# A change to a kernel

A Trainium2 kernel in raw Bass. Each change is traced through the code before it is run; then its result is given, and at the end why.

## The inputs

From the reference program:

~~~python
D_MODEL = 1024
BATCH = 1
SEQ = 256
DEPTH = 2
GRID_W = 64
CTX_LEN = 256
EPS = 1e-6
N_BRANCH = 4
BRANCH_W = 512
POOL_GROUPS = 4
POOL_GC = BRANCH_W // POOL_GROUPS
POOL_WINDOWS = (2, 4, 8, 16)
DIFF_HEADS = 4
DIFF_DH = 64
DIFF_DV = BRANCH_W // DIFF_HEADS
DIFF_QBLOCK = 128
ROPE_BASE = 10000.0
SGU_GROUPS = 4
SGU_GC = BRANCH_W // SGU_GROUPS
SGU_CHUNK = 128
NA_HEADS = 8
NA_DH = BRANCH_W // NA_HEADS
NA_WIN_R = 8
NA_WIN_C = 16
N_EXPERTS = 16
EC_CAPACITY = 2
D_EXPERT = 1024
COL_SIZES = (
    DIFF_HEADS * 2 * DIFF_DH,
    BRANCH_W,
    BRANCH_W,
    BRANCH_W,
    DIFF_HEADS * 2 * DIFF_DH,
    BRANCH_W,
    BRANCH_W,
    BRANCH_W,
    BRANCH_W,
    N_BRANCH * D_MODEL,
)
KV_COLS = sum(COL_SIZES[:4])
IN_COLS = sum(COL_SIZES)
kernel_name = "hybrid_gated_branch_dit_block"
_drawn_inputs = setup_inputs
def setup_inputs(seed: int = 0) -> dict:
    key = jax.random.key(seed)
    ks = jax.random.split(key, 24)
    nrm = lambda k, shape, s: jax.random.normal(k, shape, jnp.float32) * s
    D, L, E, F = D_MODEL, DEPTH, N_EXPERTS, D_EXPERT
    return {
        'x': nrm(ks[0], (BATCH, SEQ, D), 1.0),
        'c': nrm(ks[1], (BATCH, D), 1.0),
        'ctx': nrm(ks[2], (BATCH, CTX_LEN, D), 1.0),
        'c_ctx': nrm(ks[3], (D,), 1.0),
        'w_mod': nrm(ks[4], (L, D, 6 * D), 0.5 * D ** -0.5),
        'b_mod': nrm(ks[5], (L, 6 * D), 0.02),
        'norm1_g': 1.0 + nrm(ks[6], (L, D), 0.02),
        'norm2_g': 1.0 + nrm(ks[7], (L, D), 0.02),
        'w_in': nrm(ks[8], (L, D, IN_COLS), D ** -0.5),
        'pool_w': nrm(ks[9], (L, POOL_GROUPS, POOL_GC, POOL_GC), POOL_GC ** -0.5),
        'pool_scale': 1.0 + nrm(ks[10], (L, BRANCH_W), 0.1),
        'diff_lambda': nrm(ks[11], (L, 4, DIFF_DH), 0.1),
        'diff_subln_g': 1.0 + nrm(ks[12], (L, DIFF_DV), 0.02),
        'sgu_norm_g': 1.0 + nrm(ks[13], (L, BRANCH_W), 0.02),
        'sgu_w': nrm(ks[14], (L, SGU_GROUPS, SGU_CHUNK, SGU_CHUNK), SGU_CHUNK ** -0.5),
        'sgu_b': 1.0 + nrm(ks[15], (L, SGU_GROUPS, SGU_CHUNK), 0.1),
        'na_rpb': nrm(ks[16], (L, NA_HEADS, 2 * NA_WIN_R - 1, 2 * NA_WIN_C - 1), 0.1),
        'w_br': nrm(ks[17], (L, N_BRANCH, BRANCH_W, D), BRANCH_W ** -0.5),
        'w_out': nrm(ks[18], (L, D, D), D ** -0.5),
        'router_w': nrm(ks[19], (L, D, E), D ** -0.5),
        'moe_w1': nrm(ks[20], (L, E, D, F), D ** -0.5),
        'moe_w3': nrm(ks[21], (L, E, D, F), D ** -0.5),
        'moe_w2': nrm(ks[22], (L, E, F, D), F ** -0.5),
        'final_g': 1.0 + nrm(ks[23], (D,), 0.02),
    }
def setup_inputs(seed=0):
    import zlib
    import numpy as np
    out = dict(_drawn_inputs(seed))
    spreads = {}
    factors = {'norm1_g': 5.33,
     'norm2_g': 5.848,
     'diff_lambda': 3.451,
     'diff_subln_g': 8.0,
     'sgu_norm_g': 8.0,
     'sgu_b': 3.22,
     'na_rpb': 8.0,
     'final_g': 2.908}
    for name, (base, spread) in spreads.items():
        noise = np.random.default_rng([zlib.crc32(name.encode()), seed]).standard_normal(out[name].shape)
        drawn = base * np.exp(spread * noise) if base else spread * noise
        out[name] = __import__('jax').numpy.asarray(drawn.astype(out[name].dtype))
    for name, factor in factors.items():
        out[name] = (out[name] * factor).astype(out[name].dtype)
    return out
~~~

## The kernel

This version passes the check below. Parts that the changes do not touch are left out, as marked.

~~~python
import math
from contextlib import ExitStack
import numpy as np
import concourse.bass as bass
from concourse import mybir
D = 1024
T = 256
L = 2
GRID_W = 64
NBR = 4
E = 16
CAP = 2 * T // E
# ... lines 13 to 16 left out
KD = D // 128
# ... lines 18 to 24 left out
GROUPS = [("su", "f", 3584), ("sv", "t", 4096), ("pz", "f", 3072), ("dk", "f", 0), ("dv", "t", 512),
# ... lines 26 to 31 left out
NC_ALL = NW + NBR * KD + KD
MERGE_ORDER = (0, 2, 1, 3)
C_ID, C_SELC = 0, 128
# ... lines 35 to 77 left out
        self.sem, self.per_layer = sem, per_layer
    def at(self, layer, count):
        return self.sem, sum(self.per_layer[:layer]) + count
def streams(l):
    return 2 if l < L - 1 else 1
def by_engine(units):
    n = {"act": 0, "dve": 0}
    for u in units:
# ... lines 86 to 88 left out
    return units, n
def w_units(l):
    units, later, nw, na, nt = [], [], 0, 0, 0
    for i, (name, kind, col) in enumerate(GROUPS):
        wide = name in KV or streams(l) == 2
        tiles = 4 if wide else 2
        for ch in range(4):
            q = 4 * i + ch
            if kind == "f":
                units.append(dict(kind="w", name=name, ch=ch, q=q, tokens=2 * T if wide else T, bank=nw % 4,
                                  by="act" if name == "su" or q % 2 else "dve"))
                nw += 1
            else:
                units.append(dict(kind="part", name=name, ch=ch, q=q, banks=[(nw + m) % 4 for m in range(tiles)]))
                if ch == 3:
                    for m in range(tiles):
                        nt += m < tiles - 1
                        units.append(dict(kind="tile", name=name, m=m, q=q, bank=(nw + m) % 4, last=m == tiles - 1,
                                          sums=nt, by="act" if name == "sv" or m % 2 else "dve"))
                    nw += tiles
            for u in later:
                units.append(dict(u, bank=4 + na % 4))
# ... lines 111 to 118 left out
    units += [dict(u, bank=4 + (na + n) % 4) for n, u in enumerate(later)]
    return by_engine(units)
def splits_here(u):
    return u["kind"] == "w" or (u["kind"] == "part" and u["ch"] < 3) or (u["kind"] == "tile" and u["last"])
# ... lines 123 to 127 left out
def tr_units(l):
    blocks = attention_blocks(l)
    nb = len(blocks)
    units = []
    for i in range(attention_slots(l)):
        if i >= 7 and (i - 7) % 4 == 0 and (i - 7) // 4 < nb // 8:
            units.append(dict(kind="o", g=(i - 7) // 4, by="act", slot=i))
        if 0 <= i - 1 < nb:
            units.append(dict(kind="p", b=i - 1, a=0, by="act", slot=i))
            if blocks[i - 1][0] == "na":
                units.append(dict(kind="p", b=i - 1, a=1, by="dve", slot=i))
    for t, u in enumerate(units):
        u["t"] = t
    return by_engine(units)
# ... lines 142 to 173 left out
def build(nc, A, out):
# ... lines 175 to 180 left out
    with ctx:
# ... lines 182 to 216 left out
        with ExitStack() as mixers:
            wr = sb("wr", [128, 2, 2, 1024], f32r, mixers)
            hTr = sb("hTr", [128, 2, KD, 2 * T], f32r, mixers)
# ... lines 220 to 222 left out
        PS = ctx.enter_context(nc.psum_tensor("PS", [128, 8, 512], f32))
# ... lines 224 to 265 left out
        ident = cst[:, C_ID:C_ID + 128]
# ... lines 267 to 281 left out
        at = work[:, 4:6, :]
# ... lines 283 to 294 left out
        consts_loaded = counter("consts_loaded")
# ... lines 296 to 308 left out
        scale_cols = counter("scale_cols")
# ... lines 310 to 320 left out
        NN = [2 * n for _, _, n in norms]
        sq_done = signal("sq_done", *NN)
        mean_done = signal("mean_done", norms[0][2], 0, norms[2][2], 0, 2)
        rstd_done = signal("rstd_done", *[n for _, _, n in norms[:4]], 2)
# ... lines 325 to 329 left out
        h_lo = signal("h_lo", 8, 8)
        w_hi = signal("w_hi", NC_ALL, NC_ALL)
        w_lo = signal("w_lo", NC_ALL, NC_ALL)
        chunk_sum = signal("chunk_sum", NC_ALL - 2, NC_ALL - 2)
        rw_scaled = signal("rw_scaled", 1, 1)
        WU = [w_units(l) for l in range(L)]
        aux_sum = signal("aux_sum", *[sum(u["kind"] in AUX for u in us) for us, _ in WU])
        tile_sum = signal("tile_sum", *[max(u.get("sums", 0) for u in us) for us, _ in WU])
        w_act = signal("w_act", *[n["act"] for _, n in WU])
        w_dve = signal("w_dve", *[n["dve"] for _, n in WU])
        dve_step = counter("dve_step")
# ... lines 341 to 355 left out
        tr_made = signal("tr_made", *[len(u) for u, _ in TU])
        at_act = signal("at_act", *[n["act"] for _, n in TU])
        at_dve = signal("at_dve", *[n["dve"] for _, n in TU])
# ... lines 359 to 464 left out
        for l in range(L):
            for q in range(NW + 2):
                item("chunk", l, q, w_lo.at(l, q + 1))
            done = MOD0 if l == 0 else 0
            for u in MERGE[l]:
                for m_, k in u["mod"][:-1]:
                    mod_item(l, done + m_, k)
                item("chunk", l, NW + u["n"] + 2, w_lo.at(l, NW + u["n"] + 3))
# ... lines 473 to 476 left out
            for k in range(2, KD):
                item("chunk", l, NW + NM + k, w_lo.at(l, NW + NM + k + 1))
# ... lines 479 to 489 left out
        def tr_banks(l):
            return [(s, kp) for s in range(2) for kp in range(4)]
        def mod_pairs(l):
            order = tr_banks(l)
            if l:
                return [(s, kp, n) for n, (s, kp) in enumerate(order)]
            return [(s, kp, order.index((s, kp))) for kp in range(4) for s in range(2)]
# ... lines 497 to 512 left out
        def last_of(units, name, kind):
            n = {"act": 0, "dve": 0}
            for u in units:
# ... lines 516 to 519 left out
        def _(sync):
# ... lines 521 to 524 left out
            def load_items(lo, hi):
                for n in range(lo, hi):
                    kind, l, idx, _ = items[n]
# ... lines 528 to 533 left out
                    elif kind == "br":
                        src = A["w_br"][l, idx]
                        dst = dst[:, 0:512]
                    elif idx < NW + NM:
# ... lines 538 to 571 left out
            for n, (kind, l, idx, _) in enumerate(items):
# ... lines 573 to 576 left out
            sync.dma_start(stay[:, :], A["stay"]).then_inc(consts_loaded, 16)
            sync.dma_start(cst[:, 0:C_FIRST], A["cst"][:, 0:C_FIRST]).then_inc(consts_loaded, 16)
# ... lines 579 to 583 left out
            sync.dma_start(cst[:, C_FIRST:], A["cst"][:, C_FIRST:]).then_inc(consts_loaded, 16)
            sync.dma_start(bm[:, :, :], A["gate_bias"][0]).then_inc(gate_bias_loaded[0], 16)
            for l in range(L):
# ... lines 587 to 594 left out
                def load_slot(i, n, first):
                    _, s, turn = e_place(l, n, first)
# ... lines 597 to 601 left out
                def load_extra(n):
# ... lines 603 to 606 left out
                    elif e == 1:
# ... lines 608 to 612 left out
                def load_last():
                    for g0 in range(0, G, 2):
                        for hh in range(2):
                            for g in (g0, g0 + 1):
                                n = 5 * G + g
                                _, s, turn = e_place(l, n, False)
# ... lines 619 to 635 left out
                for n in range(ESLOT + EXTRA[l], 6 * G):
                    load_slot(0, n, True)
                with sync.Fori(1, NP[l] - 1) as i:
                    for n in range(6 * G):
                        load_slot(i, n, False)
                for n in range(5 * G):
                    load_slot(NP[l] - 1, n, False)
                load_last()
                sync.wait_ge(extra_used, sum(EXTRA[:l + 1]))
            sync.wait_ge(e_freed[3], freed_before(L, 3))
            sync.dma_start(fin_gain, A["final_g"]).then_inc(consts_loaded, 16)
            out_v = out.rearrange("o (m p) d -> p (o m) d", p=128)
            for m in range(2):
                sync.wait_ge(fin_act, m + 1)
                sync.wait_ge(fin_dve, m + 1)
                sync.dma_start(out_v[:, m, :], fin_out[:, m * D:(m + 1) * D]).then_inc(out_stored, 16)
            sync.wait_ge(out_stored, 32)
        @block.tensor
        def _(pe):
            def mm(o, a, b, first, last):
                return nc.tensor.matmul(o, a, b, start=first, stop=last)
            def take(key):
                slot, use = item_at[key]
                pe.wait_ge(loaded[slot], 16 * (use + 1))
                return ring[:, slot, :]
            def three(o, wh, wl, ah, al, first, last, weights_move):
                if weights_move:
                    mm(o, ah, wh, first, False)
                    mm(o, ah, wl, False, False)
                    return mm(o, al, wh, False, last)
                mm(o, wh, ah, first, False)
                mm(o, wh, al, False, False)
                return mm(o, wl, ah, False, last)
            def mod_post(l, n):
                part = mod_of(l, n)[1]
                if part % 3 == 2:
                    return
                pe.wait_ge(*mod_part.at(l, n + 1))
                col = 256 + 32 * (part // 3) + 16 * (part % 3)
                turned = PS[:, 7, col:col + 16].rearrange("p (j c s) -> p c j s", j=PQ, c=2)
                for c in range(2):
                    half_row = modp[:, n % 2, c::2] if part > 2 else modp[:, n % 2, c * 128:(c + 1) * 128]
                    i = mm(turned[:, c, :, :], half_row, cst[:, C_SELC:C_SELC + 8], True, True)
                if l == 0 and n == 0:
                    i.then_inc(scale_cols, 1)
                elif part % 3 == 1 or (l == 0 and n < MOD0):
                    i.then_inc(mod_cols.sem, 1)
            def mod_chunk(l, n, k):
                if ("mod", l, KD * n + k) in item_at:
                    w = take(("mod", l, KD * n + k))
                else:
                    pe.wait_ge(late_loaded[k - NSLOT], 16 * (l + 1))
                    w = late_w[:, k - NSLOT, :]
                if k == 0:
                    if n:
                        pe.wait_ge(*mod_part.at(l, n))
                    if l == 0 and n == MOD0:
                        pe.wait_ge(*mod_ready.at(0, 1))
                    if n == (MOD0 if l == 0 else 0) + len(mod_steps(l)[0]):
                        pe.wait_ge(*mod_ready.at(l, 3 if l == 0 else 1))
                o = PS[:, mod_bank(l, n), 0:MQ]
                by_fours = w.rearrange("q (a p b c) -> q a b p c", a=2, b=2, c=2)
                for j in range(PQ):
                    if mod_of(l, n)[1] in (3, 4):
                        dst = o[32 * j:32 * j + 32, :].rearrange("q (p c) -> q p c", c=2)
                        src = by_fours[:, j // 2, j % 2, :, :]
                    else:
                        dst, src = o[32 * j:32 * j + 32, :], w[:, j * MQ:(j + 1) * MQ]
                    i = nc.tensor.matmul(dst, cond[:, k, :], src,
                                         start=(k == 0), stop=(k == KD - 1),
                                         tile_position=(0, 32 * j), skip_group_check=True)
                i.then_inc(mod_step.sem, 1)
            def transposes(l, banks):
                for s, kp in banks:
                    pe.wait_ge(*xn_ready.at(2 * l, 1 + max(tile_order(2 * l).index(2 * s + j) for j in range(2))))
                    for kk in range(2):
                        for j in range(2):
                            k = 2 * kp + kk
                            i = nc.tensor.transpose(PS[:, 4 * s + kp, kk * T + j * 128:kk * T + (j + 1) * 128],
                                                    xn[:, at_tile(2 * s + j), k * 128:(k + 1) * 128], ident)
# ... lines 716 to 741 stand in the diff
                        continue
                    if l and u["kind"] == "part" and u["q"] == 6:
                        transposes(l, tr_banks(l)[4:])
                    if u["kind"] == "part":
                        q = u["q"]
                        pe.wait_ge(*w_lo.at(l, q + 1))
                        for m, bank in enumerate(u["banks"]):
                            if u["ch"] == 0:
                                free(bank)
                            for kk in range(2):
                                k = 2 * u["ch"] + kk
                                i = three(PS[:, bank, :], wr[:, q % 2, 0, kk * 512:(kk + 1) * 512],
                                          wr[:, q % 2, 1, kk * 512:(kk + 1) * 512], hTr[:, 0, k, m * 128:(m + 1) * 128],
                                          hTr[:, 1, k, m * 128:(m + 1) * 128], k == 0, k == KD - 1, True)
                            if m == len(u["banks"]) - 1:
                                i.then_inc(chunk_sum.sem, 1)
                            elif u["ch"] == 3:
                                i.then_inc(tile_sum.sem, 1)
                        continue
# ... lines 761 to 772 stand in the diff
                                      wr[:, q % 2, 1, k * 128:(k + 1) * 128], hTr[:, 0, k, 0:u["tokens"]],
# ... lines 774 to 779 stand in the diff
                        for c in range(2):
                            i = mm(bank[:, c * T:(c + 1) * T], cst[:, C_PERM:C_PERM + 128],
                                   region[u["name"]][:, 2 * u["pair"] + c, 0:T], True, True)
                        i.then_inc(aux_sum.sem, 1)
                    elif u["kind"] == "pool":
                        g = u["g"]
                        pe.wait_ge(*pooled.at(l, g + 1))
                        mm(bank[:, 0:tok], par[:, P_POOLW + g * 128:P_POOLW + (g + 1) * 128],
                           region["pz"][:, g, 0:tok], True, True).then_inc(aux_sum.sem, 1)
                    else:
                        g = u["g"]
                        pe.wait_ge(par_loaded[l], 16)
                        pe.wait_ge(*v_norm.at(l, 2 * NS))
                        for m in range(2 * NS):
                            i = mm(bank[:, m * 128:(m + 1) * 128], region["sv"][:, m, g * 128:(g + 1) * 128],
                                   par[:, P_SGUW + g * 128:P_SGUW + (g + 1) * 128], True, True)
                        i.then_inc(aux_sum.sem, 1)
                for bank in range(4, 8):
                    free(bank)
                blocks, nb = BL[l], NB[l]
                tr, tr_n = TU[l]
                def score(b):
                    kind, s, qt, h = blocks[b]
                    q, k = (region["dq"], region["dk"]) if kind == "diff" else (region["nq"], region["nk"])
                    k0, nk = (0, 2 * T) if s == 0 else (T, T)
                    if b >= 1:
                        pe.wait_ge(*exps.at(l, b))
                    for a in range(2):
                        i = mm(PS[:, a, 0:nk], q[64 * a:64 * a + 64, h, s * T + qt * 128:s * T + (qt + 1) * 128],
                               k[64 * a:64 * a + 64, h, k0:k0 + nk], True, True)
                    i.then_inc(scores.sem, 1)
                def emptied(t):
                    if t >= 2:
                        o = tr[t - 2]
                        pe.wait_ge(*own(o, at_act, at_dve).at(l, o["nth"]))
                def turn(u):
                    b = u["b"]
                    nkt = 4 if blocks[b][1] == 0 else 2
                    pe.wait_ge(*probs.at(l, b + 1))
                    emptied(u["t"])
                    for kt in range(nkt):
                        i = nc.tensor.transpose(PS[:, 2 + u["t"] % 2, kt * 128:(kt + 1) * 128],
                                                p_t[:, b % 2, u["a"], kt * 128:(kt + 1) * 128], ident)
                    i.then_inc(tr_made.sem, 1)
                def values(b):
                    kind, s, qt, h = blocks[b]
                    nkt, m0 = (4, 0) if s == 0 else (2, 2)
                    g = b // 4
                    if b % 4 == 0 and g >= 1:
                        pe.wait_ge(*o_norm.at(l, g))
                    mine = [u for u in tr if u["kind"] == "p" and u["b"] == b]
                    for u in mine:
                        pe.wait_ge(*own(u, at_act, at_dve).at(l, u["nth"]))
                    c = slice(h * 128, (h + 1) * 128)
                    for kt in range(nkt):
                        keys = slice(kt * 128, (kt + 1) * 128)
                        if kind == "diff":
                            i = mm(PS[:, 4, c], at[:, mine[0]["t"] % 2, keys], region["dv"][:, m0 + kt, c],
                                   kt == 0, kt == nkt - 1)
                            continue
                        for u in mine:
                            f = h * 128 + u["a"] * 64
                            i = nc.tensor.matmul(PS[64 * u["a"]:64 * u["a"] + 64, 4, c], region["nv"][:, m0 + kt, f:f + 64],
                                                 at[:, u["t"] % 2, keys], start=(kt == 0), stop=(kt == nkt - 1),
                                                 tile_position=(0, 64 * u["a"]))
                    i.then_inc(pv.sem, 1)
                def turn_out(u):
                    pe.wait_ge(*o_norm.at(l, u["g"] + 1))
                    emptied(u["t"])
                    for c in range(4):
                        i = nc.tensor.transpose(PS[:, 2 + u["t"] % 2, c * 128:(c + 1) * 128],
                                                on[:, c * 128:(c + 1) * 128], ident)
                    i.then_inc(tr_made.sem, 1)
                def attention(slot):
                    if slot == 0:
                        pe.wait_ge(*w_act.at(l, counts["act"]))
                        pe.wait_ge(*w_dve.at(l, counts["dve"]))
                    for u in tr:
                        if u["slot"] == slot and u["kind"] == "o":
                            turn_out(u)
# ... lines 860 to 867 left out
                for u in MERGE[l]:
                    n, j, v = u["n"], NW + u["n"], u["v"]
                    for what, arg in unit_events(u):
                        if what == "gates":
                            if arg == 0:
                                pe.wait_ge(*w_lo.at(l, j + 1))
                                if n:
                                    pe.wait_ge(*sigs.at(l, n))
                            for k in range(arg * KD // 2, (arg + 1) * KD // 2):
                                i = three(PS[:, 5, 0:tok], wr[:, j % 2, 0, k * 128:(k + 1) * 128],
                                          wr[:, j % 2, 1, k * 128:(k + 1) * 128], hTr[:, 0, k, 0:tok],
                                          hTr[:, 1, k, 0:tok], k == 0, k == KD - 1, False)
                            if arg == 1:
                                i.then_inc(chunk_sum.sem, 1)
                        elif what == "proj":
# ... lines 883 to 890 left out
                            for k in range(4):
                                c = slice(k * 128, (k + 1) * 128)
                                if n < SPLIT:
                                    i = mm(PS[:, 6, 0:tok], br[:, c], branches[:, b, k, 0:tok], k == 0, k == 3)
                                else:
                                    i = three(PS[:, 6, 0:tok], wbr(n)[:, 0, c], wbr(n)[:, 1, c],
                                              br_hi_of[b][:, k, 0:tok], br_lo_of[b][:, k, 0:tok], k == 0, k == 3, False)
                            i.then_inc(projs.sem, 1)
                        elif what == "att":
                            attention(arg)
                        elif what == "cols":
# ... lines 902 to 907 left out
                def output(k, m):
                    j = NW + NM + k
                    for n in range(2):
                        if k == 0 and 2 * m + n == 6:
                            pe.wait_ge(*gated.at(l, NM))
                        i = three(PS[:, 2 * m + n, :], wr[:, j % 2, 0, n * 512:(n + 1) * 512],
                                  wr[:, j % 2, 1, n * 512:(n + 1) * 512], hTr[:, 0, k, m * 128:(m + 1) * 128],
                                  hTr[:, 1, k, m * 128:(m + 1) * 128], k == 0, k == KD - 1, True)
                        if k == KD - 1:
                            i.then_inc(mix_sum.sem, 1)
                        elif k < KD - 2 and m == NT[l] - 1 and n == 1:
                            i.then_inc(chunk_sum.sem, 1)
                for k in range(KD - 2):
                    pe.wait_ge(*w_lo.at(l, NW + NM + k + 1))
# ... lines 922 to 924 left out
                pe.wait_ge(*w_lo.at(l, NW + NM + KD - 1))
# ... lines 926 to 928 left out
                pe.wait_ge(*w_lo.at(l, NW + NM + KD))
# ... lines 930 to 935 left out
                def turn_rows(m):
                    pe.wait_ge(*chunk_added(l, 2 * m))
                    pe.wait_ge(*chunk_added(l, 2 * m + 1))
                    for k in range(KD):
                        i = nc.tensor.transpose(PS[:, 2 * m + k // 4, k % 4 * 128:(k % 4 + 1) * 128],
                                                paired(x[:, m, :], k), ident)
# ... lines 942 to 944 left out
                def quarters(bank, n, ms, weights, moving):
                    for k in range(KD):
                        for m in ms:
                            i = nc.tensor.matmul(PS[32 * m:32 * m + 2 * E, bank, 0:n], weights(m, k), moving(m, k),
                                                 start=(k == 0), stop=(k == KD - 1), tile_position=(0, 32 * m))
                    return i
                def keep_busy(n):
                    for _ in range(n):
                        mm(PS[:, 6, 0:256], ident, cst[:, C_COS:C_COS + 256], True, True)
# ... lines 954 to 982 left out
                for j in range(2):
                    i = nc.tensor.transpose(PS[0:NS * E, 1, j * 128:(j + 1) * 128],
                                            aff[:, j, 0:NS, :].rearrange("p a b -> p (a b)"), ident)
# ... lines 986 to 995 left out
                mm(PS[:, 3, 0:NS * E], cst[:, C_TRI:C_TRI + 128], msk[:, 0, 0:NS * E], True, True)
                mm(PS[:, 3, 32:32 + NS * E], cst[:, C_ONE:C_ONE + 128], msk[:, 0, 0:NS * E], True, False)
                mm(PS[:, 3, 32:32 + NS * E], cst[:, C_TRI:C_TRI + 128], msk[:, 1, 0:NS * E], False, True)\
# ... lines 999 to 1015 left out
                def turn_tokens(i):
                    for bk, copied in enumerate((tok_act, tok_dve)):
                        when(copied, 1, 1, i)
                        for k4 in range(4):
                            ins = nc.tensor.transpose(PS[:, 2 + bk, k4 * 128:(k4 + 1) * 128],
                                                      paired(toks, 4 * bk + k4), ident)
                        ins.then_inc(xs_made.sem, 1)
                def turn_weights(i):
                    when(selg_ready, NS, NS, i)
                    for j in range(2):
                        ins = nc.tensor.transpose(PS[:, 6, j * 128:(j + 1) * 128], selg[:, j, :], ident)
                    ins.then_inc(combT_made.sem, 1)
                def turn_hidden(i):
                    when(hid_ready, 2, 2, i)
                    for bk in range(2):
                        for k4 in range(4):
                            k = 4 * bk + k4
                            ins = nc.tensor.transpose(PS[:, bk, k4 * 128:(k4 + 1) * 128],
                                                      paired(hid, k), ident)
                        ins.then_inc(hidT_made.sem, 1)
                def expert(i, first, last, w, between=None):
                    bank, done_ = ((0, h1_sum), (2, h3_sum), (4, y_sum))[w]
                    src = xsT if w < 2 else hidT
                    n = 2 * G * w
                    for j in range(2):
# ... lines 1041 to 1043 left out
                        for two in range(0, G, 2):
                            for g in (two, two + 1):
# ... lines 1046 to 1048 left out
                                elif not halves:
                                    pe.wait_ge(e_loaded[s], i * (16 * G) + 16 * (loaded_before(l, s) + turn_ + 1))
                            for kk in range(4):
# ... lines 1052 to 1054 left out
                                for h in range(2):
                                    for g in (two, two + 1):
                                        extra, s, _ = e_place(l, n + g, first)
                                        space = espace[s] if extra is None else xspace[extra]
                                        for st in range(NS):
                                            r = st * W + g * CAP
                                            ins = nc.tensor.matmul(
                                                PS[r:r + CAP, bank + h, :], src[:, k, r:r + CAP],
# ... lines 1063 to 1069 left out
                    extra, s, _ = e_place(l, n - 1, first)
                    pe.sem_inc(e_freed[s] if extra is None else extra_used, 1)
                def combine(i, j):
                    when(combT_ready, 1, 1, i)
                    for h in range(2):
                        if j == 0:
                            when(y_ready, 2, h + 1, i)
                        elif NS == 2:
                            when(comb_x, 2 * NT[l], 2 * (h + 1), i)
                        for st in range(NS):
                            rows = slice(st * W, (st + 1) * W)
                            mm(PS[:, comb_bank(l, j, h) + st, :], combT[rows, j, :], ysb[rows, h * 512:(h + 1) * 512], True, True)\
# ... lines 1082 to 1106 left out
                if l == 0:
                    when(combT_ready, 1, 1, NP[l] - 1)
                    for j in range(2):
                        for h in range(2):
                            when(y_ready, 2, h + 1, NP[l] - 1)
                            for st in range(2):
                                rows = slice(st * W, (st + 1) * W)
                                mm(PS[:, last_bank(j, h, st), :], combT[rows, j, :], ysb[rows, h * 512:(h + 1) * 512],
# ... lines 1115 to 1120 left out
        def _(act):
            act.wait_ge(consts_loaded, 32)
# ... lines 1123 to 1125 left out
            def high(l, j):
# ... lines 1127 to 1130 left out
                if j >= 2:
                    act.wait_ge(*chunk_sum.at(l, j - 1))
                nc.scalar.activation(wr[:, j % 2, 0, :], ring[:, slot, :], ACT.Copy).then_inc(w_hi.sem, 1)
# ... lines 1134 to 1147 left out
            def part_high(l, t):
# ... lines 1149 to 1152 left out
                    s, kp, _ = mod_pairs(l)[t]
                    nc.scalar.activation(hTr[:, 0, 2 * kp:2 * kp + 2, s * T:(s + 1) * T],
                                         htmp[:, t % 4, :].rearrange("p (k t) -> p k t", k=2), ACT.Copy)\
                        .then_inc(h_hi.sem, 1)
            def part_modulated(l, t):
                    s, kp, turned = mod_pairs(l)[t]
                    act.wait_ge(*xt_ready.at(l, turned + 1))
                    if t >= 4:
                        act.wait_ge(*h_lo.at(l, t - 3))
                    for kk in range(2):
                        k = 2 * kp + kk
                        ins = nc.scalar.activation(htmp[:, t % 4, kk * T:(kk + 1) * T],
                                                   PS[:, 4 * s + kp, kk * T:(kk + 1) * T],
# ... lines 1166 to 1178 left out
            def context_step(l, q):
                if q in (0, 1):
                    squares(2 * l, l - 1, q + 2, q + 3)
                elif q in (6, 8):
                    part_modulated(l, q - 2)
                elif q in (7, 9):
# ... lines 1185 to 1187 left out
            for l in range(L):
# ... lines 1189 to 1197 left out
                units, counts = WU[l]
                n_aux = 0
                for u in units:
# ... lines 1201 to 1207 left out
                    bank = PS[:, u["bank"], :]
                    if u["kind"] == "pool":
                        g = u["g"]
                        act.wait_ge(*aux_sum.at(l, n_aux))
                        nc.scalar.activation(region["pz"][:, g, 0:tok], bank[:, 0:tok], ACT.Copy,
                                             scale=par[:, P_PSC + g:P_PSC + g + 1]).then_inc(w_act.sem, 1)
                        continue
                    if u["kind"] == "tile":
                        act.wait_ge(*(chunk_sum.at(l, u["q"] + 1) if u["last"] else tile_sum.at(l, u["sums"])))
                        o, w = region[u["name"]][:, u["m"], :], 512
                    else:
                        act.wait_ge(*chunk_sum.at(l, u["q"] + 1))
                        w = u["tokens"]
                        o = region[u["name"]][:, u["ch"], 0:w]
                    if u["name"] in ("su", "sv"):
                        nc.scalar.activation(o, bank[:, 0:w], ACT.Gelu_apprx_tanh).then_inc(w_act.sem, 1)
                    elif u["name"] == "nq":
                        nc.scalar.activation(tiles_turned(o), query_tiles(bank[:, 0:w]), ACT.Copy, scale=0.125)\
                            .then_inc(w_act.sem, 1)
                    elif u["name"] == "dq":
                        nc.scalar.activation(o, bank[:, 0:w], ACT.Copy, scale=0.125).then_inc(w_act.sem, 1)
                    else:
                        nc.scalar.activation(o, bank[:, 0:w], ACT.Copy).then_inc(w_act.sem, 1)
                blocks, nb = BL[l], NB[l]
                tr, tr_n = TU[l]
                def attention(i_):
                    for u in tr:
                        if u["slot"] == i_ and u["kind"] == "o":
                            _, s, qt, _ = blocks[4 * u["g"]]
# ... lines 1237 to 1247 left out
                    elif (i_ - 5) % 4 == 0 and 0 <= g < NG[l]:
                        _, s, qt, _ = blocks[4 * g]
# ... lines 1250 to 1297 left out
                for u in MERGE[l]:
# ... lines 1299 to 1302 left out
                    for e, (what, arg) in enumerate(unit_events(u)):
# ... lines 1304 to 1307 left out
                        elif what == "gates" and arg == 1:
                            act.wait_ge(*chunk_sum.at(l, NW + n + 1))
# ... lines 1310 to 1321 left out
                for k in range(KD):
                    act.wait_ge(*merged.at(l, NM - KD + k + 1))
                    act.wait_ge(*chunk_sum.at(l, NW + NM))
                    nc.scalar.activation(hTr[:, 0, k, 0:tok], mT[l][:, k, :], ACT.Copy, scale=0.5).then_inc(m_hi.sem, 1)
# ... lines 1326 to 1397 left out
        def _(pool):
# ... lines 1399 to 1422 left out
            for l in range(L):
# ... lines 1424 to 1443 left out
                pool.wait_ge(consts_loaded, 48)
# ... lines 1445 to 1486 left out
        def _(dve):
# ... lines 1488 to 1492 left out
            def low(l, j):
                if j >= NC_ALL:
                    return
                slot, _ = item_at["chunk", l, j]
                dve.wait_ge(*w_hi.at(l, j + 1))
                nc.vector.tensor_tensor(wr[:, j % 2, 1, :], ring[:, slot, :], wr[:, j % 2, 0, :].bitcast(f32),
                                        ALU.subtract).then_inc(w_lo.sem, 1)
# ... lines 1500 to 1538 left out
            def part_low(l, t):
                    s, kp, _ = mod_pairs(l)[t]
                    dve.wait_ge(*h_hi.at(l, t + 1))
                    nc.vector.tensor_tensor(hTr[:, 1, 2 * kp:2 * kp + 2, s * T:(s + 1) * T],
                                            htmp[:, t % 4, :].rearrange("p (k t) -> p k t", k=2),
                                            hTr[:, 0, 2 * kp:2 * kp + 2, s * T:(s + 1) * T].bitcast(f32),
                                            ALU.subtract).then_inc(h_lo.sem, 1)
            def part_modulated(l, t):
                    s, kp, turned = mod_pairs(l)[t]
                    dve.wait_ge(*xt_ready.at(l, turned + 1))
                    if t >= 4:
                        dve.wait_ge(*h_lo.at(l, t - 3))
                    for kk in range(2):
                        k = 2 * kp + kk
                        ins = nc.vector.tensor_scalar(htmp[:, t % 4, kk * T:(kk + 1) * T],
                                                      PS[:, 4 * s + kp, kk * T:(kk + 1) * T],
# ... lines 1555 to 1572 left out
            def context_step(l, q):
                if q == 2:
                    mean_square(2 * l, 1)
                elif q in (3, 4):
                    normalise(2 * l, 1, (q - 3,))
                elif q in (6, 8):
                    part_modulated(l, q - 1)
                elif q in (7, 9):
                    part_low(l, q - 3)
                    part_low(l, q - 2)
            dve.wait_ge(consts_loaded, 32)
# ... lines 1584 to 1594 left out
            for l in range(L):
# ... lines 1596 to 1618 left out
                dve.wait_ge(consts_loaded, 48)
                units, counts = WU[l]
                n_aux = 0
                sv_last = last_of(units, "sv", "tile")
                for u in units:
# ... lines 1624 to 1628 left out
                    if u.get("by") == "dve":
                        bank = PS[:, u["bank"], :]
                        if u["kind"] == "rope":
# ... lines 1632 to 1635 left out
                            step(nc.vector.tensor_tensor(turned, bank.rearrange("p (a b) -> p a b", a=2), sin2, ALU.mult))
# ... lines 1637 to 1639 left out
                        elif u["kind"] == "f":
# ... lines 1641 to 1644 left out
                            step(nc.vector.scalar_tensor_tensor(
                                out=t_.rearrange("p (m q) -> p m q", q=128),
                                in0=bank[:, 0:tok].rearrange("p (m q) -> p m q", q=128),
# ... lines 1648 to 1651 left out
                        else:
                            if u["kind"] == "tile":
                                dve.wait_ge(*(chunk_sum.at(l, u["q"] + 1) if u["last"] else tile_sum.at(l, u["sums"])))
                                o, w = region[u["name"]][:, u["m"], :], 512
                            else:
                                dve.wait_ge(*chunk_sum.at(l, u["q"] + 1))
                                w = u["tokens"]
                                o = region[u["name"]][:, u["ch"], 0:w]
                            if u["name"] == "nq":
                                nc.vector.tensor_scalar(tiles_turned(o), query_tiles(bank[:, 0:w]), 0.125, None, ALU.mult)\
                                    .then_inc(w_dve.sem, 1)
                            elif u["name"] == "dq":
                                nc.vector.tensor_scalar(o, bank[:, 0:w], 0.125, None, ALU.mult).then_inc(w_dve.sem, 1)
                            else:
                                nc.vector.tensor_copy(o, bank[:, 0:w]).then_inc(w_dve.sem, 1)
# ... lines 1667 to 1746 left out
                def projection_low(n):
                    if n >= NM:
                        return
                    slot, _ = item_at["br", l, n]
# ... lines 1751 to 1754 left out
                def merged_low(k):
                    dve.wait_ge(*m_hi.at(l, k + 1))
                    nc.vector.scalar_tensor_tensor(out=hTr[:, 1, k, 0:tok], in0=mT[l][:, k, :], scalar=0.5,
                                                   in1=hTr[:, 0, k, 0:tok].bitcast(f32), op0=ALU.mult,
                                                   op1=ALU.subtract).then_inc(m_lo.sem, 1)
                for u in MERGE[l]:
# ... lines 1761 to 1765 left out
                    for e, ((what, arg), after) in enumerate(zip(events, events[1:] + [(None, None)])):
# ... lines 1767 to 1772 left out
                        elif what == "proj":
# ... lines 1774 to 1792 left out
                        elif what == "cols":
# ... lines 1794 to 1796 left out
                        elif what == "mod":
# ... lines 1798 to 1966 left out
            dve.wait_ge(consts_loaded, 64)
# ... lines 1968 to 1978 left out
def input_blocks(w):
    rows = w.reshape(L, KD, 128, -1).transpose(0, 2, 1, 3)
    blocks = np.empty((L, NW + NBR * KD, 128, KD * 128), np.float32)
    for q in range(NW):
        _, form, c = GROUPS[q // 4]
# ... lines 1984 to 2032 left out
    d.update(w_in=input_blocks(a["w_in"]), w_br=branch_blocks(a["w_br"]), na_rpb=position_bias(a["na_rpb"]))
    d.update(par=par, stay=stay, cst=shape_constants(), gate_bias=gate_bias, final_g=np.ascontiguousarray(wide(a["final_g"])))
# ... lines 2035 to 2046 left out
~~~

## The check

Each version is built for the chip and then run in the instruction-level simulator with its race detector on. The run must end, and the outputs must be finite and agree with the reference within bounds. A version can fail by a data race, a semaphore race, a deadlock, NaN or inf, wrong values, a read of memory that it has not written, or a refusal by the build. The simulator fills memory that was never written with NaN and refuses most reads of bytes that still belong to an earlier tile.

## Change 1, to the kernel above

~~~diff
--- before.py
+++ after.py
@@ -716,26 +716,44 @@
                     i.then_inc(xt_ready.sem, 1)
             pe.wait_ge(consts_loaded, 32)
             pe.wait_ge(cond_ready, 2)
+            def keep_warm(n, bank):
+                for _ in range(n):
+                    mm(PS[:, bank, 0:128], ident, ident, True, True)
             for k in range(KD):
                 mod_chunk(0, 0, k)
-            transposes(0, tr_banks(0)[0:6])
+                if k > 2:
+                    transposes(0, tr_banks(0)[k - 3:k - 2])
             mod_chunk(0, 1, 0)
             mod_post(0, 0)
             for k in range(1, KD):
+                keep_warm(2, 5)
                 mod_chunk(0, 1, k)
+            transposes(0, tr_banks(0)[5:6])
             mod_post(0, 1)
+            keep_warm(4, 6)
             pe.wait_ge(*mod_ready.at(0, 1))
             for l in range(L):
                 NS = streams(l)
                 tok = NS * T
                 transposes(l, tr_banks(l)[6:] if l == 0 else tr_banks(l)[:4])
-                pe.wait_ge(consts_loaded, 48)
                 units, counts = WU[l]
                 held = {}
                 def free(bank):
                     if bank in held:
                         o = held[bank]
                         pe.wait_ge(*own(o, w_act, w_dve).at(l, o["nth"]))
+                def first_chunks(*us):
+                    for c, kp in ((0, 0), (0, 1), (1, 0), (0, 2), (1, 1), (0, 3), (1, 2), (1, 3)):
+                        if kp == 0:
+                            pe.wait_ge(*w_lo.at(0, c + 1))
+                        if c == 0:
+                            pe.wait_ge(*h_lo.at(0, 2 * kp + 2))
+                        for k in (2 * kp, 2 * kp + 1):
+                            i = three(PS[:, us[c]["bank"], 0:us[c]["tokens"]], wr[:, c, 0, k * 128:(k + 1) * 128],
+                                      wr[:, c, 1, k * 128:(k + 1) * 128], hTr[:, 0, k, 0:us[c]["tokens"]],
+                                      hTr[:, 1, k, 0:us[c]["tokens"]], k == 0, k == KD - 1, False)
+                        if kp == 3:
+                            i.then_inc(chunk_sum.sem, 1)
                 for u in units:
                     if u["kind"] == "tile":
                         held[u["bank"]] = u
@@ -761,12 +779,15 @@
                     free(u["bank"])
                     held[u["bank"]] = u
                     bank = PS[:, u["bank"], :]
-                    if u["kind"] == "w":
+                    if u["kind"] == "w" and l == 0 and u["q"] < 2:
+                        if u["q"] == 0:
+                            first_chunks(u, units[1])
+                    elif u["kind"] == "w":
                         q = u["q"]
                         pe.wait_ge(*w_lo.at(l, q + 1))
                         for k in range(KD):
                             if q == 0 and k % 2 == 0:
-                                pe.wait_ge(*h_lo.at(l, k + 2 if l == 0 else k // 2 + 1))
+                                pe.wait_ge(*h_lo.at(l, k // 2 + 1))
                             if l and q == 12 and k == 0:
                                 pe.wait_ge(*h_lo.at(l, 8))
                             i = three(bank[:, 0:u["tokens"]], wr[:, q % 2, 0, k * 128:(k + 1) * 128],
@@ -774,6 +795,7 @@
                                       hTr[:, 1, k, 0:u["tokens"]], k == 0, k == KD - 1, False)
                         i.then_inc(chunk_sum.sem, 1)
                     elif u["kind"] == "rope":
+                        pe.wait_ge(consts_loaded, 48)
                         for v in units:
                             if v["kind"] == "w" and v["name"] == u["name"] and v["ch"] // 2 == u["pair"]:
                                 pe.wait_ge(*own(v, w_act, w_dve).at(l, v["nth"]))
~~~

### Trace

1. Diff inventory.
 - `keep_warm(n, bank)`: new helper, fp32 128×128 matmuls of `ident` into columns 0:128 of one bank.
 - Mod chunk 0: transposes of banks 0 to 4 now follow its steps k=3..7.
 - Mod chunk 1: two warm matmuls into bank 5 before each of k=1..7. The transpose of bank 5 moves behind the chunk, and `keep_warm(4, 6)` follows `mod_post(0, 1)`.
 - PE's wait `consts_loaded, 48` moves from the layer head to each rope unit.
 - `first_chunks`: layer 0 chunks 0 and 1 interleave, touching `w_lo`, `h_lo`, `chunk_sum`, `wr`, `hTr` and two banks.
 - The `h_lo` wait in the ordinary branch loses its `l == 0` form.

2. Transpose order. `tr_banks(0)` gives (0,0)..(0,3),(1,0)..(1,3), banks 0..7. For k=3 the slice is `[0:1]`, for k=5 `[2:3]`, for k=7 `[4:5]`. Then `[5:6]`, then `[6:]`. Each bank is turned once, in the old order, so the n-th `xt_ready` increment still names the same bank. For layer 0 `turned` is `order.index((s, kp))`, which matches.

3. Could these transposes damage the open mod group? In the old code, banks 0..5 were written right after chunk 0 with no wait on `mod_part`, and stayed live through chunk 1. `mod_bank` is left out. The old order makes sense only if chunks 0 and 1 accumulate in 6 or 7. The has_written clear of a starting matmul covers only its own 2 KiB bank, per the Trainium skill's PSUM page, so groups in 6 or 7 keep their bits.

4. Do the mid-chunk waits make a cycle? At k=3, mod steps 1..4 are done and PE waits `xn_ready` for tiles 0 and 1. Up to k=6 only s=0 banks are turned. The s=1 wait comes at k=7, after the final mod step of chunk 0. A cycle would need an engine behind `xn_ready` to wait for a later step of chunk 0 before tiles 0 and 1 are normalised. The producer order and `tile_order` are not printed. The split at s=1 is consistent with a mod consumer sitting before the second pair; no printed line shows a consumer before the first. This stays a modest uncertainty.

5. Bank 5 and the warm matmuls. At k=1..7 of chunk 1, `mm(PS[:, 5, 0:128], ident, ident, True, True)` runs. Bank 5 holds nothing yet, because its transpose comes after k=7. A reader, `part_modulated` with (s,kp)=(1,1), waits `xt_ready` 6, which follows on PE. Matmuls complete in program order, so the transpose overwrites the warm data. `ident` is in `cst[:, 0:C_FIRST]`, covered by the preceding wait for 32. The fp32 operands and output are legal, and 128 columns fit one bank.

6. Delaying bank 5: does chunk 1 need something that waits for `xt_ready` 6? `mod_chunk(0, 1, 0)` waits `mod_part` 1 and `mod_post(0, 1)` waits `mod_part` 2. Modulation uses columns derived from these two posts, so its readers of `xt_ready` belong behind them. The transpose also precedes the `mod_part` 2 wait. No circle appears.

7. Bank 6 before `mod_ready`. `keep_warm(4, 6)` writes columns 0:128, where a mod sum may have stood. `mod_post(0, 1)` first waits `mod_part.at(0, 2)` and then reads `modp`, so the row has been copied out of PSUM by then. The same wait covers chunk 0's row. This assumes `mod_of(0, 1)` is not a part with `part % 3 == 2`, where the post would return early. The condition `n < MOD0` for `mod_cols` supports that both first parts are posted. The posted columns lie in bank 7, from 256 up, so ACT or DVE reading them does not meet bank 6. Bank 6's transpose comes later on PE.

8. The moved constants wait. Which PE reads precede it now? Transposes read `ident`, and w and part units read `wr` and `hTr`. The pool unit reads `par` and `region["pz"]`, and the spatial unit reads `par` after `par_loaded`. `C_PERM` is read only in rope, behind the new wait. Later uses (`C_COS`, `C_TRI`, `C_ONE`) come after layer 0's ropes. The removed wait did not count the `par` DMA. The fourth increment (`fin_gain`) is issued after all experts, so 48 can only be met by the first three.

9. `first_chunks` arguments. GROUPS[0] is `su`, form `f`. `units[0]` is q=0, bank 0; with `later` empty, `units[1]` is q=1, bank 1. `streams(0)` is 2, so both take 512 tokens, one full bank. The lines that fill `later` are left out, but `su` feeds no rope, pool or spatial matmul of its own.

10. Hand run:
 - (0,0): `w_lo` 1, `h_lo` 2, k=0,1 into bank 0.
 - (0,1): `h_lo` 4, k=2,3.
 - (1,0): `w_lo` 2, k=0,1 into bank 1.
 - (0,2): `h_lo` 6. (1,1): k=2,3.
 - (0,3): `h_lo` 8, k=6,7, stop, `chunk_sum` 1.
 - (1,2), (1,3): stop, `chunk_sum` 2.
 `mod_pairs(0)` is kp-major, so steps 2kp and 2kp+1 deliver both halves of k=2kp,2kp+1. The count 2kp+2 is exactly enough and equals the old `k + 2`.

11. Is bank 1 still holding transposed data when (1,0) starts it? Bank 1 is (s=0, kp=1), modulated at step t=2. `h_lo` 4 was awaited at (0,1) and covers t=0..3; each `part_low` follows `h_hi`, which follows the modulated value in `htmp`. Bank 1 has been read. Bank 0 is t=0, covered by `h_lo` 2. Readers still at work for t≥4 are in banks 2, 3, 6 and 7. The (1,0) entry placed after (0,1) is enough for this.

12. `wr` reuse: `high(0, 2)` overwrites `wr[:, 0]` and waits `chunk_sum` 1, which is attached to the last matmul reading that half. `high(0, 3)` waits 2, after the last read of `wr[:, 1]`. Both hold. ACT empties bank 0 on `chunk_sum` 1 while PE fills bank 1, so they are in different banks.

13. New demand: `w_lo` 2 before chunk 0 ends. `high` waits on `chunk_sum` only for `j >= 2` and `low` only on `w_hi`. The danger is `high(0, 1)` issued behind ACT's evacuation of unit 0. That call site is left out. The two-deep `wr`, the item list that runs to `NW + 2`, and the merge's `NW + u["n"] + 2` show a lookahead of two, so chunk 1 is split ahead of the unit loop. If it falls behind the last `part_low`, PE only waits longer.

14. Skipped unit 1: `free(1)` finds nothing held, `held[1]` is set, and no second sum is issued. Unit 4 onwards finds the holders as before. In layer 1 the `elif` branch runs and uses `k // 2 + 1`, the old layer 1 value. Open groups in banks 0 and 1 have separate zero regions.

15. Weighing. The riskiest new access is the start of bank 1 during modulation, closed by `pe.wait_ge(*h_lo.at(0, 2 * kp + 2))` at (0,1). What remains is hang risk from unprinted issue orders (steps 4 and 13), with printed evidence leaning against it. The forecast is a pass; the next likeliest result is a deadlock.

Verdict before the run: it passes the check (chance of passing: 84 in 100).

### Result

The version passed the check. It also gave the right result on a Trainium2 chip.

## Why change 1 passed

A near version failed with a data race:

~~~text
PsumBankConflict: PSUM bank conflict (core 0): PE WRITE(PS) and the earlier DVE READ(PS) both use PSUM bank 7, partitions 0-31, and nothing orders them: the earlier instruction is DVE instruction #8 and engine PE is only synchronized with DVE instructions through #7.
[cut]
~~~

From that version to this one:

~~~diff
--- before.py
+++ after.py
@@ -717,7 +717,7 @@
             pe.wait_ge(consts_loaded, 32)
             pe.wait_ge(cond_ready, 2)
-            def keep_warm(n):
+            def keep_warm(n, bank):
                 for _ in range(n):
-                    mm(PS[:, 7, 0:128], ident, ident, True, True)
+                    mm(PS[:, bank, 0:128], ident, ident, True, True)
             for k in range(KD):
                 mod_chunk(0, 0, k)
@@ -726,10 +726,10 @@
             mod_chunk(0, 1, 0)
             mod_post(0, 0)
+            for k in range(1, KD):
+                keep_warm(2, 5)
+                mod_chunk(0, 1, k)
             transposes(0, tr_banks(0)[5:6])
-            for k in range(1, KD):
-                mod_chunk(0, 1, k)
-                keep_warm(2)
             mod_post(0, 1)
-            keep_warm(4)
+            keep_warm(4, 6)
             pe.wait_ge(*mod_ready.at(0, 1))
             for l in range(L):
~~~

The easiest place to break is the bank chosen for the warm matmuls. The near version sent them to bank 7, twice after each remaining step of chunk 1 and four more times after `mod_post(0, 1)`. Its message reports a PE write and an earlier DVE read in bank 7 with nothing ordering them. It gives the read only as DVE instruction #8, without its line. Likely it takes the columns that `mod_post(0, 0)` put there, or empties a mod sum; `mod_bank` and those DVE lines are left out. Columns 0:128 against 256 and up give no protection: the Trainium skill's PSUM page guards by bank and 32-partition quadrant, not by address.

Here `keep_warm(2, 5)` writes bank 5 before `transposes(0, tr_banks(0)[5:6])` fills it. Its reader waits `xt_ready.at(l, turned + 1)`, that is 6 for (1,1), so no reader can be in the bank yet. The near version turned bank 5 before the loop, so the transpose had to move as well.

`keep_warm(4, 6)` follows `pe.wait_ge(*mod_part.at(l, n + 1))` inside `mod_post(0, 1)`, which orders PE behind the emptied row, and bank 6 is transposed only later.

In `first_chunks`, bank 1 starts after the `h_lo` 4 wait at (0,1), which covers its reader at t=2.

The trace in hindsight. The forecast was right. Steps 5 and 7 decided it: bank 5 has no reader before its transpose, and bank 6 is touched only after the `mod_part` 2 wait. Step 11 closes the start of bank 1.



Step 3 inferred the mod banks, since `mod_bank` is left out. Step 7 assumed that `mod_post(0, 1)` does not return early. Steps 4 and 13 rested on unprinted ACT and DVE issue orders. The pass settles that no hang arises from them, but does not print the mod banks. Step 7 keeps posted-column readers apart from bank 6 by bank; the near version shows a bank 7 choice failing.

To carry over. When filler matmuls are added to keep TensorE busy, check for each call that no other engine can still be reading any columns of the target bank in the written quadrants, and that its next real content is written later on PE.
